# A change to a kernel

A Trainium2 kernel in Tile. Each change is traced through the code before it is run; then its result is given, and at the end why.

## The inputs

From the reference program:

~~~python
D_MODEL = 1024
BATCH = 1
SEQ = 2048
DEPTH = 1
W_RWKV = D_MODEL // 2
HD_RWKV = 64
H_RWKV = W_RWKV // HD_RWKV
LORA_DECAY = 32
LORA_ICLR = 32
LORA_GATE = 96
GN_EPS = 64e-5
W_GLA = D_MODEL - W_RWKV
DV_GLA = 128
H_GLA = W_GLA // DV_GLA
DK_GLA = DV_GLA // 2
LORA_GK = 16
GK_NORMALIZER = 16.0
GLA_CHUNK = 64
GLA_EPS = 1e-5
D_FF = ((8 * D_MODEL // 3 + 255) // 256) * 256
RMS_EPS = 1e-6
RWKV_SPLITS = (W_RWKV, W_RWKV, W_RWKV, LORA_DECAY, LORA_ICLR, LORA_GATE)
GLA_SPLITS = (H_GLA * DK_GLA, H_GLA * DK_GLA, W_GLA, W_GLA, LORA_GK)
D_RWKV_IN = sum(RWKV_SPLITS)
D_GLA_IN = sum(GLA_SPLITS)
D_IN = D_RWKV_IN + D_GLA_IN
kernel_name = "hymba_rwkv7_gla_swiglu"
_first_inputs = setup_inputs
_narrow_inputs = setup_inputs
~~~

The reference program's inputs, by name, type and shape:

~~~text
x: float32 [1, 2048, 1024]
rms1_g: float32 [1, 1024]
w_in: float32 [1, 1024, 3248]
mu_shift: float32 [1, 1696]
decay_base: float32 [1, 512]
decay_up: float32 [1, 32, 512]
iclr_base: float32 [1, 512]
iclr_up: float32 [1, 32, 512]
gate_up: float32 [1, 96, 512]
k_k: float32 [1, 512]
k_a: float32 [1, 512]
r_k: float32 [1, 8, 64]
lnx_w: float32 [1, 512]
lnx_b: float32 [1, 512]
gk_up: float32 [1, 16, 256]
gk_bias: float32 [1, 256]
gla_norm_g: float32 [1, 128]
w_out: float32 [1, 1024, 1024]
rms2_g: float32 [1, 1024]
ffn_gate: float32 [1, 1024, 2816]
ffn_up: float32 [1, 1024, 2816]
ffn_down: float32 [1, 2816, 1024]
final_g: float32 [1024]
~~~

## The kernel

This version passes the check below. Parts that the changes do not touch are left out, as marked.

~~~python
from contextlib import ExitStack
import heapq
import itertools
import math
import numpy as np
import concourse.bass as bass
import concourse.tile as tile
from concourse import mybir
F32 = mybir.dt.float32
F32R = mybir.dt.float32r
BF16 = mybir.dt.bfloat16
I32 = mybir.dt.int32
AF = mybir.ActivationFunctionType
ALU = mybir.AluOpType
PSUM = bass.MemoryType.PSUM
DRAM = bass.MemoryType.DRAM
D = 1024
KT = D // 128
D_FF = 2816
NF = D_FF // 128
BLK = 512
NCH = BLK // 64
NPR = BLK // 128
HP = 4
NZ = 26
CDEC = math.exp(-0.5)
RMS_EPS = 1e-6
GN_EPS = 64e-5
GLA_EPS = 1e-5
ZR, ZK, ZV, ZL, ZG, ZQ, ZKG, ZVG, ZOG = 0, 4, 8, 12, 13, 14, 16, 18, 22
V_MU, V_DB, V_IB, V_KK, V_KA, V_RK, V_LW, V_LB, V_GB, V_NG, V_G1 = 0, 14, 18, 22, 26, 30, 34, 38, 42, 44, 45
NV = 53
C_ID, C_MS, C_MI, C_CA, C_SEL, C_ONE, C_CEN, C_DEL = 0, 128, 192, 256, 384, 386, 514, 642
NC_ = 642 + 256
# ... lines 35 to 41 left out
    same = (p // 64)[:, None] == (p // 64)[None, :]
# ... lines 43 to 51 left out
class Order:
    HOP = 70.0
    AHEAD = 400.0
    def __init__(self, nc):
        self.nc = nc
        self.free = {}
        self.written, self.read = {}, {}
        self.old, self.tags = {}, {}
        self.done, self.locks = {}, {}
        self.at = 0
        self.f32r = self.ln = False
        self.live = {}
        self.n = 0
    def pool(self, p):
        return Slots(self, p)
    def cost(self, i):
# ... lines 68 to 151 left out
    def check(self):
        tags = {}
        for x, (tag, a, b, bufs) in self.live.items():
            if a is not None:
                tags.setdefault((tag, bufs), []).append((a, b, x))
        for (tag, bufs), l in tags.items():
            ev = sorted([(a, 1, x) for a, b, x in l] + [(b + 0.5, -1, x) for a, b, x in l])
            c, held = 0, []
            for _, d, x in ev:
                c += d
                held = held + [x] if d > 0 else [y for y in held if y != x]
                assert c <= bufs, (tag, bufs, held)
    def run(self, streams):
        q = [[0.0, n, name, gen, filler] for n, (name, gen, filler) in enumerate(streams)]
        waiting = {}
        while q:
# ... lines 168 to 183 left out
            elif isinstance(r, str):
# ... lines 185 to 187 left out
                else:
                    waiting.setdefault(r, []).append(s)
            elif r[0] == "set":
                t = max(s[0], end, pe if s[4] else 0.0)
# ... lines 192 to 196 left out
            elif r[0] == "lock":
                if self.locks.get(r[1]):
                    waiting.setdefault(("lock", r[1]), []).append(s)
                else:
                    self.locks[r[1]] = s[2]
# ... lines 202 to 215 left out
class Slots:
    def __init__(self, order, pool):
        self.order, self.pool = order, pool
    def tile(self, shape, dtype, name, tag=None, bufs=None):
        kw = {} if bufs is None else {"bufs": bufs}
        if tag is not None:
            kw["tag"] = tag
        t = self.pool.tile(shape, dtype, name=name, **kw)
        o = self.order
        key = (id(self.pool), tag or name)
        x = t.tensor.name
        l = o.tags.setdefault(key, [])
        if bufs:
            o.live[x] = [key[1], None, None, bufs]
            if len(l) >= bufs:
                p = l[-bufs]
                o.old[x] = lambda: max(o.written.get(p, (0.0,))[0], o.read.get(p, (0.0,))[0]) + o.HOP
        l.append(x)
        return t
class K:
    def __init__(self, tc, T, ins, out, mix_out=None):
        self.tc, self.nc, self.T, self.I, self.out = tc, tc.nc, T, ins, out
        self.mix_out = mix_out
    def build(self):
        tc, nc = self.tc, self.nc
        with ExitStack() as ctx:
            self.dram = ctx.enter_context(tc.tile_pool(name="dram", bufs=1, space=DRAM))
            self.mix = self.mix_out if self.mix_out is not None else \
                self.dram.tile([self.T // 128, 128, KT, 128], F32, name="mix")
            self.small = ctx.enter_context(tc.tile_pool(name="small", bufs=2))
            self.base = ctx.enter_context(tc.tile_pool(name="base", bufs=1))
            self.phase_a(ctx)
            self.phase_b()
    def rsqrt(self, x, n, name):
        y = self.small.tile([128, n], F32, name=name + "_y")
        t = self.small.tile([128, n], F32, name=name + "_t")
        self.newton(x, y, t)
        return y
    def newton(self, x, y, t):
        nc = self.nc
        nc.vector.tensor_scalar(out=y.bitcast(I32), in0=x.bitcast(I32), scalar1=-0.5, scalar2=float(0x5F3759DF),
                                op0=ALU.mult, op1=ALU.add)
        for _ in range(3):
            nc.vector.tensor_tensor(out=t, in0=y, in1=y, op=ALU.mult)
            nc.vector.scalar_tensor_tensor(out=t, in0=t, scalar=-0.5, in1=x, op0=ALU.mult, op1=ALU.mult)
            nc.vector.scalar_tensor_tensor(out=y, in0=t, scalar=1.5, in1=y, op0=ALU.add, op1=ALU.mult)
# ... lines 262 to 264 left out
    def row_rs(self, ss, keep=None):
        nc = self.nc
        x = self.small.tile([128, 1], F32, name="rn_x")
        nc.vector.tensor_tensor(out=x, in0=ss[:, 0:1], in1=ss[:, 1:2], op=ALU.add)
        nc.vector.tensor_scalar(out=x, in0=x, scalar1=1.0 / D, scalar2=RMS_EPS, op0=ALU.mult, op1=ALU.add)
        y = self.small.tile([128, 1], F32, name="rn_y") if keep is None else keep
        t = self.small.tile([128, 1], F32, name="rn_t")
# ... lines 272 to 277 left out
    def row_scale(self, x, junk, keep=None):
        nc = self.nc
        ss = self.small.tile([128, 2], F32, name="rn_ss")
        for i in range(2):
            nc.scalar.activation(out=junk, in_=x[:, i * 512:i * 512 + 512], func=AF.Square, accum_out=ss[:, i:i + 1])
        return self.row_rs(ss, keep)
    def phase_a(self, ctx):
        tc, nc, I = self.tc, self.nc, self.I
        self.ca = ca = ctx.enter_context(tc.tile_pool(name="ca", bufs=1))
        self.s = ctx.enter_context(tc.tile_pool(name="s", bufs=2))
        self.pp = ctx.enter_context(tc.tile_pool(name="pp", bufs=1, space=PSUM))
        self.hs = self.dram.tile([self.T, D], F32, name="hs")
        self.ssb = self.base.tile([128, self.T // 128, 2], F32, name="ssb")
        self.rsb = self.base.tile([128, self.T // 128], F32, name="rsb")
        self.g2 = self.base.tile([128, KT], F32, name="g2")
        self.n2, self.nb_, self.wf = {}, {}, []
        self.x0 = []
        for k in range(KT):
            x = self.s.tile([128, NPR, 128], F32, name="xk", **self.X0[k])
            nc.sync.dma_start(out=x, in_=self.xcols(0, k))
            self.x0.append(x)
        self.ident = self.base.tile([128, 128], F32, name="ident")
        nc.sync.dma_start(out=self.ident, in_=self.I["cst"][:, C_ID:C_ID + 128])
        nc.sync.dma_start(out=self.g2, in_=I["g2"])
        self.vec = vec = ca.tile([128, NV], F32, name="vec")
        nc.sync.dma_start(out=vec, in_=I["vec"])
        cst = ca.tile([128, C_ONE - 128 + 128], F32, name="cst")
        nc.sync.dma_start(out=cst[:, 0:C_ONE - 128], in_=I["cst"][:, 128:C_ONE])
        nc.sync.dma_start(out=cst[:, C_ONE - 128:], in_=I["cst"][:, C_CEN:C_CEN + 128])
        raw = self.s.tile([128, 128 + 256], F32, name="cst_raw", tag="ta", bufs=5)
# ... lines 308 to 312 left out
        self.dlt = ca.tile([128, 256], BF16, name="dlt")
        nc.scalar.copy(out=self.dlt, in_=raw[:, 128:])
        self.one = ca.tile([128, 128], F32R, name="one")
        nc.scalar.copy(out=self.one, in_=raw[:, 0:128])
        self.scn = ca.tile([128, NCH, 64], BF16, name="scn")
# ... lines 318 to 320 left out
        self.om = ca.tile([128, 14], F32, name="om")
        nc.vector.tensor_scalar(out=self.om, in0=vec[:, V_MU:V_MU + 14], scalar1=-1.0, scalar2=1.0,
                                op0=ALU.mult, op1=ALU.add)
        self.hv = ca.tile([128, NV], F32, name="hv")
        nc.vector.tensor_scalar(out=self.hv, in0=vec, scalar1=0.5, scalar2=None, op0=ALU.mult)
        self.oka = ca.tile([128, 4], F32, name="oka")
        nc.vector.tensor_scalar(out=self.oka, in0=self.hv[:, V_KA:V_KA + 4], scalar1=-1.0, scalar2=1.0,
                                op0=ALU.mult, op1=ALU.add)
        self.tu = ca.tile([128, 8, 64], F32, name="tu")
        nc.gpsimd.memset(self.tu, 0.0)
        self.cr = ca.tile([128, 14], F32, name="cr")
        nc.gpsimd.memset(self.cr, 0.0)
        self.S = []
        for hp in range(HP):
            pair = [ca.tile([128, 128], F32, name=f"S{hp}_{i}") for i in range(2)]
# ... lines 336 to 339 left out
        for j in range(2):
            t = ca.tile([128, 128], F32, name=f"SG{j}")
# ... lines 342 to 351 left out
    def stacks(self):
        nc = self.nc
        def stack(name, n, order):
            raw = self.s.tile([96, n], F32, name="wst_raw", tag="ta", bufs=5)
            for i in range(3):
                nc.sync.dma_start(out=raw[32 * i:32 * i + 32, :], in_=self.I[name])
            w = self.s.tile([96, n], F32R, name="w_" + name, bufs=1)
            nc.scalar.copy(out=w, in_=raw)
            lo = slice(32 * order, 32 * order + 32)
            nc.vector.tensor_tensor(out=w[lo, :], in0=raw[lo, :], in1=w[lo, :].bitcast(F32), op=ALU.subtract)
            return w
# ... lines 363 to 365 left out
        self.wg = self.ca.tile([96, 512], F32, name="wg")
        nc.sync.dma_start(out=self.wg, in_=self.I["gup"])
    SEQZ = [ZL, ZK, ZR, ZV, ZQ, ZKG, ZVG, ZK + 1, ZR + 1, ZV + 1, ZVG + 1, ZG, ZOG, ZK + 2, ZR + 2, ZV + 2, ZOG + 1,
            ZQ + 1, ZKG + 1, ZK + 3, ZR + 3, ZV + 3, ZVG + 2, ZVG + 3, ZOG + 2, ZOG + 3]
    SEQL = [ZL, ZK, ZR, ZV, ZQ, ZKG, ZVG, ZK + 1, ZR + 1, ZV + 1, ZVG + 1, ZK + 2, ZR + 2, ZV + 2, ZG, ZOG,
            ZK + 3, ZR + 3, ZV + 3, ZOG + 1, ZQ + 1, ZKG + 1, ZVG + 2, ZVG + 3, ZOG + 2, ZOG + 3]
    def streams(self):
        nb = self.T // BLK
        def each(f, m):
            for b in range(nb):
                for i in range(m):
                    yield from f(b, i)
        return [("b", each(self.stage_b, HP), False), ("a2", each(self.stage_a2, HP), False),
                ("e", self.evac(nb), False), ("w", self.weights(nb), False), ("x", self.rows(nb), False), ("p", self.prep_a(nb, 0), False), ("p", self.prep_a(nb, 1), False),
                ("a", each(self.stage_a, HP), False), ("g", each(self.gmix, 2), False),
                ("ow", self.out_w(nb), False), ("om", self.out_m(nb), False), ("oe", self.out_e(nb), False), ("fw", self.ffn_w(nb), False), ("np", self.prep_l(nb), False), ("nt", self.prep_t(nb), False),
                ("z", itertools.chain(self.zmm(nb), self.out_mm(nb)), True)]
    X0 = [dict(tag="xb", bufs=4)] * 4 + [dict(tag="gq", bufs=1), dict(tag="gkk", bufs=1)] + [dict(tag="gso", bufs=2)] * 2
    def xcols(self, b, k):
        xb = self.I["x"][b * BLK:(b + 1) * BLK, :].rearrange("(j p) d -> p j d", p=128)
        return xb[:, :, k * 128:(k + 1) * 128]
    def pt(self, tag, name, shape, bufs=1):
        return self.pp.tile(shape, F32, name=name, tag=tag, bufs=bufs)
    def zd(self, name, shape, i):
        return self.pt(f"zd{i % 2}", name, shape)
    def ma(self, name, shape):
        return self.pt("ma", name, shape, 2)
    def mb(self, name, shape):
        return self.pt("mb", name, shape)
    def mg(self, name, shape):
        return self.pt("mg", name, shape)
    def tz(self, name):
        return self.s.tile([128, BLK], F32, name=name, tag="tz", bufs=3)
    def ta(self, name):
        return self.s.tile([128, BLK], F32, name=name, tag="ta", bufs=5)
    def tb(self, name):
        return self.s.tile([128, BLK], F32, name=name, tag="tb", bufs=2)
    def tg(self, name):
        return self.s.tile([128, BLK], F32, name=name, tag="tg", bufs=2)
    def rms(self, ss):
        nc = self.nc
        s1 = self.small.tile([128, NPR], F32, name="ss1")
        nc.vector.tensor_reduce(out=s1, in_=ss, op=ALU.add, axis=mybir.AxisListType.X)
        nc.vector.tensor_scalar(out=s1, in0=s1, scalar1=1.0 / D, scalar2=RMS_EPS, op0=ALU.mult, op1=ALU.add)
        return self.rsqrt(s1, NPR, "rn0")
    def nstat0(self):
        nc = self.nc
        ss = self.small.tile([128, NPR, KT], F32, name="ss0", bufs=1)
# ... lines 414 to 423 left out
    def nstat(self, b):
        nc = self.nc
        ss = self.small.tile([128, NPR, 2], F32, name="ss", bufs=1)
        for j in range(NPR):
            for i in range(2):
                x = self.s.tile([128, 512], F32, name="x", tag="xb", bufs=4)
                r0 = b * BLK + j * 128
                nc.sync.dma_start(out=x, in_=self.I["x"][r0:r0 + 128, 512 * i:512 * i + 512])
                yield
                nc.scalar.activation(out=x, in_=x, func=AF.Square, accum_out=ss[:, j, i:i + 1])
                yield
        return self.rms(ss)
    def rows(self, nb):
        nc = self.nc
        self.xs, self.nhl = {}, {}
        for b in range(nb):
            if b:
                yield f"pt{b - 1}.{KT - 1}"
                yield f"pt{b - 1}.{KT - 2}"
                rs = yield from self.nstat(b)
            else:
                rs = self.nstat0()
                yield
            x = self.x0 if not b else []
            def load(k):
                t = self.s.tile([128, NPR, 128], F32, name="xk", tag="xb", bufs=4)
                nc.sync.dma_start(out=t, in_=self.xcols(b, k))
                x.append(t)
            if b:
                for k in range(4):
                    load(k)
                yield
            for k in range(KT):
                if k % 2:
                    for j in range(NPR):
                        nc.scalar.activation(out=x[k][:, j, :], in_=x[k][:, j, :], func=AF.Copy, scale=rs[:, j:j + 1])
                else:
                    nc.vector.tensor_tensor(out=x[k], in0=x[k], in1=rs.unsqueeze(2).to_broadcast([128, NPR, 128]),
                                            op=ALU.mult)
                self.xs[b, k] = x[k]
                yield ("set", f"xs{b}.{k}")
                if b and 2 < k < KT - 1:
                    yield f"pt{b}.{k - 3}"
                    load(k + 1)
                    yield
                if not b and k == 3:
                    self.stacks()
                    yield
    def prep_a(self, nb, odd):
        nc = self.nc
        for b in range(nb):
            for k in range(odd, KT, 2):
                yield f"xs{b}.{k}"
                x = self.xs.pop((b, k))
                if not odd:
                    if b:
                        yield f"zk{b - 1}.{k // 2}"
                    self.nhl[b, k] = [self.s.tile([128, 2, BLK], F32R, name=n, bufs=4) for n in ("nh", "nl")]
# ... lines 482 to 503 left out
    def weights(self, nb):
# ... lines 505 to 507 left out
        for b in range(nb):
            for i, ct in enumerate(self.SEQL if b == nb - 1 else self.SEQZ):
                src = self.I["win"][ct].rearrange("p (k c) -> p k c", k=KT)
                raws = []
                for h in range(2):
                    raw = self.s.tile([128, 4, 128], F32, name="w_raw", bufs=2)
# ... lines 514 to 519 left out
                whi = self.s.tile([128, KT, 128], F32R, name="w_hi", bufs=2)
                wlo = self.s.tile([128, KT, 128], F32R, name="w_lo", bufs=2)
# ... lines 522 to 573 left out
    def shift(self, ps, i, rows=128):
        nc = self.nc
        sh = self.s.tile([128, BLK + 1], F32, name="sh", bufs=1)
        nc.gpsimd.tensor_copy(out=sh[0:rows, 0:1], in_=self.cr[0:rows, i:i + 1])
        nc.scalar.activation(out=sh[0:rows, 1:], in_=ps[0:rows], func=AF.Copy,
                             scale=self.vec[0:rows, V_MU + i:V_MU + i + 1])
        yield
        nc.gpsimd.tensor_copy(out=self.cr[0:rows, i:i + 1], in_=sh[0:rows, BLK:BLK + 1])
        return sh
    def shifted(self, ps, i, o, rows=128):
        sh = yield from self.shift(ps, i, rows)
        self.nc.vector.scalar_tensor_tensor(out=o[0:rows], in0=ps[0:rows], scalar=self.om[0:rows, i:i + 1],
                                            in1=sh[0:rows, 0:BLK], op0=ALU.mult, op1=ALU.add)
    def lora_l(self, b, ps, used):
# ... lines 588 to 596 left out
        dw, da, dg = [self.s.tile([96, BLK], F32R, name=n, bufs=1) for n in ("dw", "da", "dg")]
        self.lo["dw", b], self.lo["da", b], self.lo["dg", b] = dw, da, dg
        for src, dst, same, lo in ((th[0:32], dw, 0, 2), (t1[32:64], da, 1, 2), (t1[64:96], dg, 2, 1)):
# ... lines 600 to 606 left out
    def lora_g(self, b, ps, used):
        nc = self.nc
        t2 = self.tz("lor")
        yield from self.shifted(ps, 13, t2, rows=96)
        yield used
        if b:
            yield f"b{b * HP - 1}"
        sg = self.lo["sg", b] = self.s.tile([96, BLK], F32, name="sg", bufs=1)
        nc.scalar.activation(out=sg, in_=t2[0:96], func=AF.Tanh, scale=0.5)
        yield
        nc.vector.tensor_scalar(out=sg, in0=sg, scalar1=0.5, scalar2=0.5, op0=ALU.mult, op1=ALU.add)
        yield ("set", f"g{b}")
    def rkv_z(self, b, ct, ps, used):
# ... lines 620 to 622 left out
        if ct == ZK + hp:
            if n > 1:
                yield f"a{n - 2}"
            o = self.s.tile([128, BLK], F32, name="k", bufs=2)
# ... lines 627 to 629 left out
        elif ct == ZR + hp:
            o = self.rkv[n][0] = self.s.tile([128, BLK], F32, name="r", bufs=2)
            yield from self.shifted(ps, hp, o)
            yield used
        else:
            sh = yield from self.shift(ps, 8 + hp)
            v = self.rkv[n][2] = self.s.tile([128, NPR, 2, 64], F32, name="v", bufs=2)
# ... lines 637 to 645 left out
    def decay_g(self, b, j):
# ... lines 647 to 669 left out
        pc = self.small.tile([128, NCH], F32, name="gpc", bufs=2)
        nc.gpsimd.tensor_copy(out=pc.unsqueeze(2), in_=c3(eb)[:, :, 63:64])
        self.dec = pc, eb, m
    def gla_z(self, b, ct, ps, used):
        nc, s = self.nc, self.s
        i = b * 2 + (ct - ZQ if ct < ZKG else ct - ZKG if ct < ZVG else (ct - ZVG) // 2 if ct < ZOG else (ct - ZOG) // 2)
        if ct < ZKG:
            if i:
                yield f"gm{i - 1}"
            q = s.tile([128, BLK], F32, name="gq", bufs=1)
# ... lines 680 to 682 left out
        elif ct < ZVG:
            k = s.tile([128, BLK], F32, name="gkk", bufs=1)
# ... lines 685 to 687 left out
        elif ct < ZOG:
            h = (ct - ZVG) % 2
            if not h:
                self.V = s.tile([128, 2, NPR, 128], F32, name="gV", bufs=1)
            V = self.V
# ... lines 693 to 705 left out
        else:
# ... lines 707 to 709 left out
            so = s.tile([128, BLK], F32, name="gso", bufs=2)
# ... lines 711 to 716 left out
    WRAW = [[("w_raw", 2)] * 2 + [("w_dup", 1), ("w_iup", 1), ("dw", 1), ("da", 1), ("k", 2), ("r", 2)],
            [("w_raw", 2)] * 2 + [("gq", 1), ("gkk", 1)] + [("gso", 2)] * 2 + [("tg", 2)] * 2]
    def jobs(self, nb):
        n, m = (nb - 1) * NPR, nb * NPR
        return [(t, 0, 0) for t in range(n)] + [(t, 1, 1) for t in range(m)] + [(t, 0, 2) for t in range(n, m)]
    def out_w(self, nb):
# ... lines 723 to 725 left out
        for x in range(3):
            raws = []
            for k in range(KT):
# ... lines 729 to 733 left out
                raw = self.s.tile([128, 512], F32, name="wo_raw", tag=tag, bufs=bufs)
# ... lines 735 to 740 left out
            def sub(k):
                h, l = self.wo[x, k]
                eng = nc.vector if k % 2 else nc.gpsimd
                eng.tensor_tensor(out=l, in0=raws[k], in1=h.bitcast(F32), op=ALU.subtract)
            for k in range(KT):
                if not k % 2:
                    if x < 2:
                        yield f"ok{k // 2}" if x else f"zk{b}.{k // 2}"
                        pair = [self.s.tile([128, 2, BLK], F32R, name="wo", tag=t, bufs=4) for t in ("nh", "nl")]
                    else:
                        pair = [self.bt("W2", "wo", [128, 2, BLK], F32R) for _ in range(1 if k == KT - 2 else 2)]
                        if k == KT - 2:
                            pair.append([self.s.tile([128, BLK], F32R, name="wo", tag="k", bufs=2) for _ in range(2)])
# ... lines 754 to 762 left out
    def out_m(self, nb):
# ... lines 764 to 767 left out
        for n, (t, _, _) in enumerate(self.jobs(nb)):
# ... lines 769 to 772 left out
            for i in range(2):
                raw = self.s.tile([128, 4, 128], F32, name="mraw", tag="xb", bufs=4)
# ... lines 775 to 780 left out
            mh, ml = [self.s.tile([128, KT, 128], F32R, name=m, tag=g, bufs=2) for m, g in (("mh", "w_hi"), ("ml", "w_lo"))]
# ... lines 782 to 807 left out
    def out_e(self, nb):
        nc = self.nc
        yield "evac"
        junk = self.s.tile([128, BLK], F32, name="osq", tag="dg", bufs=1)
        for n, (t, d, x) in enumerate(self.jobs(nb)):
            r = slice(t * 128, t * 128 + 128)
            c = slice(d * 512, d * 512 + 512)
            h = self.s.tile([128, 512], F32, name="hx", tag="tz", bufs=3)
# ... lines 816 to 826 left out
    def rscale(self, b):
        nc = self.nc
        bs = slice(b * NPR, b * NPR + NPR)
        s1, s2 = self.ssb[:, bs, 0], self.ssb[:, bs, 1]
        nc.vector.tensor_tensor(out=s1, in0=s1, in1=s2, op=ALU.add)
        nc.vector.tensor_scalar(out=s1, in0=s1, scalar1=1.0 / D, scalar2=RMS_EPS, op0=ALU.mult, op1=ALU.add)
        self.newton(s1, self.rsb[:, bs], s2)
# ... lines 834 to 874 left out
    def ffn_w(self, nb):
# ... lines 876 to 881 left out
        g = self.s.tile([128, D], F32, name="raw", tag="bk", bufs=1)
# ... lines 883 to 887 left out
        for i in range(2):
            yield from self.wsplit(g[:, i * 512:i * 512 + 512], "wg", nc.vector)
    def xload(self, half, k, i, n):
        r0 = half * 1024 + n * 512
        hb = self.hs[r0:r0 + 512, :].rearrange("(j p) d -> p j d", p=128)
        x = self.bt("xr", "hk", [128, 4, 128])
        kk = k + 4 * i
        self.nc.sync.dma_start(out=x, in_=hb[:, :, kk * 128:(kk + 1) * 128])
        return x
    def xturn(self, half, k, i, n, x, psum, cls):
        nc = self.nc
        b = half * 2 + n
# ... lines 900 to 920 left out
    def xsums(self, k):
        nc = self.nc
        X = {(i, n): self.X.pop((k, i, n)) for i in range(2) for n in range(2)}
        for c, o, a, b in (("T1", (0, 0), (0, 1), (0, 0)), ("T3", (0, 1), (1, 1), (0, 1)),
                           ("T2", (1, 1), (1, 1), (0, 0)), ("T4", (1, 0), (1, 0), (1, 1))):
            nc.gpsimd.tensor_tensor(out=X[o], in0=X[a], in1=X[b], op=ALU.subtract)
            yield None, None
            yield c, X[o]
    def xsplit(self, c, k, src):
        nc = self.nc
        if k < 2:
            h, l = [self.bt("n2", "n2", [128, 512], F32R) for _ in range(2)]
        else:
            hl = self.bt("n4", "n2", [128, 2, 512], F32R)
            h, l = hl[:, 0], hl[:, 1]
        nc.scalar.copy(out=h, in_=src)
        yield
        nc.vector.tensor_tensor(out=l, in0=src, in1=h.bitcast(F32), op=ALU.subtract)
        self.n2[c, k] = h, l
        yield
    def wsplit(self, src, name, eng):
        nc = self.nc
        hl = self.bt("W", name, [128, 2, 512], F32R)
        nc.scalar.copy(out=hl[:, 0], in_=src)
        yield
        eng.tensor_tensor(out=hl[:, 1], in0=src, in1=hl[:, 0].bitcast(F32), op=ALU.subtract)
        self.wf.append(hl)
        yield
    def stage_a(self, b, hp):
# ... lines 950 to 956 left out
        hs = slice(hp * 128, (hp + 1) * 128)
        Pm = s.tile([128, NCH, 65], F32, name="Pm", bufs=3)
        nc.gpsimd.memset(Pm[:, :, 0:1], 1.0)
        c3 = lambda ap: ap.rearrange("p (c t) -> p c t", t=64)
        p4 = lambda ap: ap.rearrange("p (a x t) -> p a x t", x=2, t=64)
        u = self.ma("u", [128, BLK])
        nc.tensor.matmul(out=u, lhsT=self.wd_s[:, hs], rhs=self.lo["dw", b], start=True, stop=True)
        u2 = self.ma("u", [128, BLK])
        nc.tensor.matmul(out=u2, lhsT=self.wa_s[:, hs], rhs=self.lo["da", b], start=True, stop=True)
# ... lines 966 to 985 left out
        rin = self.small.tile([128, NPR, 2], F32, name="rin")
# ... lines 987 to 1006 left out
        bk = s.tile([128, NPR, 4, 64], F32, name="bk", bufs=1)
# ... lines 1008 to 1011 left out
        art = s.tile([128, 4 * NPR + 1, 64], F32, name="ar", bufs=2)
# ... lines 1013 to 1020 left out
        uv = [s.tile([128, 2, 2, 128], F32, name="uv", bufs=4) for _ in range(2)]
# ... lines 1022 to 1031 left out
        e = s.tile([128, 2, NPR, 2, 64], F32, name="e", bufs=1)
        br = [s.tile([128, 4, 4, 64], F32, name="br", bufs=4) for _ in range(2)]
# ... lines 1034 to 1063 left out
        prh = self.s.tile([128, BLK], F32R, name="prh", tag="ta", bufs=5)
        prl = self.s.tile([128, BLK], F32R, name="prl", tag="ta", bufs=5)
        nc.scalar.copy(out=prh, in_=pr)
# ... lines 1067 to 1074 left out
        bv = s.tile([128, BLK], F32, name="bv", bufs=2)
# ... lines 1076 to 1080 left out
    def stage_a2(self, b, hp):
# ... lines 1082 to 1086 left out
        ed = s.tile([128, 32, 8], F32, name="ed", tag="lt", bufs=1)
# ... lines 1088 to 1092 left out
        ln = s.tile([128, 32, 32], F32, name="ln", bufs=1)
        nc.vector.transpose(out=ln, in_=ed.unsqueeze(2).to_broadcast([128, 32, 4, 8]))
        R = s.tile([128, NPR, 2, 2, 64], F32, name="R", bufs=2)
# ... lines 1096 to 1100 left out
        nc.scalar.copy(out=R[:, :, 0].rearrange("p a h d -> p a (h d)"), in_=atp)
        lm = s.tile([128, 32, 8], F32, name="lm", bufs=1)
        nc.gpsimd.tensor_copy(out=lm, in_=self.dlt.rearrange("p (k i) -> p k i", i=8))
        lt = s.tile([128, 32, 8], F32, name="lt", bufs=1)
# ... lines 1105 to 1121 left out
        ui = s.tile([128, 8, 32], F32, name="ui", tag="lt", bufs=1)
        nc.vector.transpose(out=ui.rearrange("p a (i x) -> p i x a", x=4), in_=lm.rearrange("p k i -> p i k"))
        W = s.tile([128, 8, 32], F32, name="W", tag="lm", bufs=1)
        nc.vector.transpose(out=W.rearrange("p a k -> p (a k)"), in_=ui.rearrange("p a k -> p (a k)"))
        yield 1500.0
        up = lambda par: slice(64 * par, 64 * par + 32)
        lw = lambda par: slice(64 * par + 32, 64 * par + 64)
        tu = self.tu
        ps = self.mb("zt", [128, 2, 8, 32])
# ... lines 1131 to 1150 left out
        X = R
# ... lines 1152 to 1166 left out
        ar = art[:, :4 * NPR].rearrange("p (a x) t -> p a x t", x=4)
        nc.scalar.copy(out=ar[:, :, 0:4:3, :], in_=wtp.rearrange("p a (x t) -> p a x t", x=2))
        self.ab[n_] = (Pm, ar, uv, X)
        yield ("set", f"x{n_}")
    def stage_b(self, b, hp):
# ... lines 1172 to 1175 left out
        Pm, ar, uv, X = self.ab.pop(n)
        br, bv = self.bb.pop(n)
        col = lambda base: self.vec[:, base + hp:base + hp + 1]
        hs = slice(hp * 128, (hp + 1) * 128)
        S = self.S[hp]
        y = self.tb("y").rearrange("p (a v) -> p a v", v=128)
        for c in range(NCH):
# ... lines 1183 to 1191 left out
            st = s.tile([128, 128], F32, name="st", bufs=1)
            nc.scalar.activation(out=st, in_=so, func=AF.Copy, scale=Pm[:, c, 64:65])
            yield
            nc.vector.tensor_tensor(out=uvc[q], in0=yp[q, c % 4], in1=X[q, j, 1].rearrange("p h v -> p (h v)"),
                                    op=ALU.add)
            yield
            for h in range(2):
                nc.tensor.matmul(out=ch[:, c % 4, h, :],
                                 lhsT=br[c // 4][:, c % 4, 2 * h:2 * h + 2, :].rearrange("p x t -> p (x t)"),
# ... lines 1201 to 1214 left out
                for x in range(2):
                    r = slice(64 - 64 * x, 128 - 64 * x)
                    nc.vector.tensor_tensor(out=yj[r], in0=yp[r, x:4:2, :], in1=yj[r], op=ALU.add)
            yield
        yield ("set", f"bc{n}")
        sq = self.pt("yp", "ysq", [128, BLK])
        nc.scalar.activation(out=sq, in_=y.rearrange("p a v -> p (a v)"), func=AF.Square)
        yield
        va = self.small.tile([128, 2 * NPR], F32, name="va")
# ... lines 1224 to 1237 left out
        gp = self.pt("ch", "gp", [128, BLK])
        nc.tensor.matmul(out=gp, lhsT=self.wg[:, hs], rhs=self.lo["sg", b], start=True, stop=True)
        yield
        nc.vector.scalar_tensor_tensor(out=bv, in0=ytp, scalar=col(V_LW), in1=bv, op0=ALU.mult, op1=ALU.add)
        m = yn
        p4 = lambda ap: ap.rearrange("p (a x t) -> p a x t", x=2, t=64)
        for par in range(2):
            nc.vector.scalar_tensor_tensor(out=p4(m)[:, :, par, :], in0=p4(bv)[:, :, 1 - par, :], scalar=col(V_LB),
                                           in1=p4(gp)[:, :, par, :], op0=ALU.add, op1=ALU.mult)
        yield
        self.store_mix(b, hp, m)
        yield ("set", f"b{n}")
    def store_mix(self, b, k, m):
        t0 = b * NPR
        self.nc.sync.dma_start(out=self.mix[t0:t0 + NPR, :, k, :].rearrange("j p c -> p j c"),
                               in_=m.rearrange("p (j c) -> p j c", c=128))
    def gmix(self, b, jj):
# ... lines 1255 to 1258 left out
        SG = self.SG[jj]
# ... lines 1260 to 1265 left out
        nc.scalar.copy(out=kt, in_=kp)
        yield ("unlock", "mg")
        yield
        SS = s.tile([128, NCH, 128], F32, name="gss", bufs=1)
# ... lines 1270 to 1272 left out
        for par in range(2):
# ... lines 1274 to 1281 left out
            if not par:
# ... lines 1283 to 1285 left out
                ps = d
            dps.append(ps)
        for c in range(NCH):
            st = s.tile([128, 128], F32, name="gst", bufs=1)
# ... lines 1290 to 1296 left out
        for h in range(2):
# ... lines 1298 to 1321 left out
            va = self.small.tile([128, NPR], F32, name="gva")
# ... lines 1323 to 1344 left out
    SEQ = {
# ... lines 1346 to 1349 left out
        "n2": [("Pm", 3)] * 3 + [("r", 2)] * 2 + [("v", 2)] * 2 + [("ta", 5)] * 5 + [("uv", 4)] * 4 + [("tb", 2)] * 2
              + [("bv", 2)] * 2 + [("gq", 1), ("gkk", 1)] + [("gso", 2)] * 2 + [("tg", 2)] * 2
              + [("sh", 1), ("sg", 1)],
        "xr": [("w_raw", 2)],
        "xf": [("dw", 1), ("da", 1), ("w_dup", 1), ("w_iup", 1)],
        "xg": [("gV", 1), ("ln", 1)],
        "S": [("xb", 4)],
        "C": [("tz", 3)] * 3 + [("dg", 1)] + [("k", 2)] * 2,
        "P8": [("ma", 2), ("mb", 1), ("mg", 1), ("zd0", 1), ("ma", 2), ("zd1", 1), ("ch", 1), ("yp", 1)],
        "h": [("xb", 4)] * 4 + [("tz", 3)] * 3 + [("dg", 1)],
        "sq": [("k", 2)],
        "xl": [("k", 2)],
        "hr": [("nh", 4)] * 4 + [("nl", 4)] * 4,
        "R12": [("e", 1), ("gss", 1)] + [("ar", 2)] * 2 + [("R", 2)] * 2 + [("gV", 1), ("ln", 1)] + [("w_hi", 2)] * 2
               + [("w_lo", 2)] * 2,
    }
    def bt(self, cls, name, shape, dtype=F32):
        seq = self.SEQ[cls]
        i = self.nb_[cls] = self.nb_.get(cls, -1) + 1
        tag, bufs = seq[i % len(seq)]
        return (self.pp if cls == "P8" else self.s).tile(shape, dtype, name=name, tag=tag, bufs=bufs)
    def phase_b(self):
        nc, I, T = self.nc, self.I, self.T
        self.hid = {(h, n): self.dram.tile([NF, 128, 512], F32, name=f"hid{h}_{n}")
                    for h in range(T // 1024) for n in range(2)}
        self.xd = self.dram.tile([KT // 2, 7, 128, 512], F32, name="xd")
        self.gbf, self.norms = None, []
        self.td = self.dram.tile([NF // 4, 4, 128, 2, 512], F32, name="td")
        for half in range(T // 1024):
            more = (half + 1) * 1024 < T
            self.up(half, more)
            self.load = iter([(k, i) for k in range(KT // 2) for i in range(7)]) if more else iter([])
            if more:
                for n in range(2):
                    self.down(half, n)
            else:
                self.down_s(half)
            for _ in self.load:
                raise AssertionError
    XN = ["X11", "X21", "X22", "T1", "T3", "T2", "T4"]
    def up(self, half, more):
        nc, I = self.nc, self.I
        for f in range(NF):
# ... lines 1393 to 1398 left out
            g1, g2, u1, u2 = [t[:, i * 512:i * 512 + 512] for t in (g, u) for i in range(2)]
            def split(src, name, eng=nc.vector):
                for _ in self.wsplit(src, name, eng):
                    pass
            if not self.first:
                split(g1, "wg")
                split(g2, "wg")
            self.first = []
            S = []
            def comb(a, b, op):
                t = self.bt("S", "S", [128, 512])
                nc.gpsimd.tensor_tensor(out=t, in0=a, in1=b, op=op)
                return t
            s1 = comb(u1, u2, ALU.add)
            s2 = comb(s1, g1, ALU.subtract)
            s3 = comb(g1, u1, ALU.subtract)
            s4 = comb(g2, s2, ALU.subtract)
            def prod(x):
                w = self.wf.pop(0)
                ps = self.bt("P8", "up", [128, 512])
                for k in range(KT // 2):
                    ks = slice(k * 128, (k + 1) * 128)
                    h, l = self.n2[x, k]
                    nc.tensor.matmul(out=ps, lhsT=w[:, 0, ks], rhs=h, start=(k == 0), stop=False)
                    nc.tensor.matmul(out=ps, lhsT=w[:, 0, ks], rhs=l, start=False, stop=False)
                    nc.tensor.matmul(out=ps, lhsT=w[:, 1, ks], rhs=h, start=False, stop=(k == KT // 2 - 1))
                return ps
            ct = lambda: self.bt("C", "C", [128, 512])
            def add(o, ps, b, op=ALU.add):
                nc.vector.tensor_tensor(out=o, in0=ps, in1=b, op=op)
# ... lines 1429 to 1431 left out
            nc.scalar.activation(out=b, in_=b, func=AF.Silu)
            split(s2, "ws", nc.gpsimd)
            add(a, prod("T2"), a)
            split(s3, "ws", nc.gpsimd)
            c = ct()
            add(c, prod("T3"), a)
            split(s1, "ws", nc.gpsimd)
            p5 = prod("T1")
            add(a, p5, a)
            d = ct()
            add(d, p5, c)
            split(s4, "ws", nc.gpsimd)
            add(a, prod("X22"), a)
# ... lines 1445 to 1469 left out
    def down(self, half, n):
        nc, I = self.nc, self.I
        r0 = half * 1024 + n * 512
        if self.gbf is None:
            self.gbf = self.s.tile([128, D], F32, name="gbf", tag="bk", bufs=1)
            nc.sync.dma_start(out=self.gbf, in_=I["gf"].partition_broadcast(128))
        P = [self.bt("P8", "dn", [128, 512]) for _ in range(8)]
        for f in range(NF):
# ... lines 1478 to 1495 left out
            for t in range(4):
                ts = slice(t * 128, t * 128 + 128)
                for d in range(2):
                    ds = slice(d * 512, d * 512 + 512)
                    ps = P[2 * t + d]
                    nc.tensor.matmul(out=ps, lhsT=hh[:, ts], rhs=wh[:, ds], start=(f == 0), stop=False)
                    nc.tensor.matmul(out=ps, lhsT=hh[:, ts], rhs=wl[:, ds], start=False, stop=False)
                    nc.tensor.matmul(out=ps, lhsT=hl[:, ts], rhs=wh[:, ds], start=False, stop=(f == NF - 1))
            if f > 1:
                for _ in range(1):
# ... lines 1506 to 1522 left out
    def down_s(self, half):
        nc, I = self.nc, self.I
        r0 = half * 1024
        NG = NF // 4
        hid = [[self.hid[half, n][:, :, :][0:NG * 4].rearrange("(g a b) p c -> g b p a c", a=2, b=2)[:, b]
                for b in range(2)] for n in range(2)]
        wd = I["wd"][0:NG * 512, :].rearrange("(g a b p) c -> g b p a c", a=2, b=2, p=128)
        acc = [[self.bt("n2", "acc", [128, 512]) for _ in range(7)] for _ in range(4)]
        rows = lambda n, t: slice(r0 + n * 512 + t * 128, r0 + n * 512 + t * 128 + 128)
        def split(src, cls, eng):
            h, l = [self.bt(cls, "sp", [128, 2, 512], F32R) for _ in range(2)]
            nc.scalar.copy(out=h, in_=src)
            eng.tensor_tensor(out=l, in0=src, in1=h.bitcast(F32), op=ALU.subtract)
            return [(h[:, a], l[:, a]) for a in range(2)]
        pool = nc.gpsimd.tensor_tensor
        for g in range(NG):
            def load(n, b):
                t = self.bt("hr", "hr", [128, 2, 512])
                nc.sync.dma_start(out=t, in_=hid[n][b][g])
                return t
            def weight(b, d, eng):
                raw = self.bt("raw", "raw", [128, 2, 512])
                src = self.td[g, d] if b is None else wd[g, b][:, :, d * 512:d * 512 + 512]
                nc.sync.dma_start(out=raw, in_=src)
                return split(raw, "R12", eng)
            if not g:
                a11 = [self.bt("xr", "hr", [128, 512]) for _ in range(2)]
                x = []
                for a in range(2):
                    nc.sync.dma_start(out=a11[a], in_=hid[0][0][g][:, a])
                    h, l = [self.bt("xf", "hh", [128, 512], F32R) for _ in range(2)]
                    nc.scalar.copy(out=h, in_=a11[a])
                    nc.vector.tensor_tensor(out=l, in0=a11[a], in1=h.bitcast(F32), op=ALU.subtract)
                    x.append((h, l))
            else:
                t11 = load(0, 0)
                a11 = [t11[:, a] for a in range(2)]
                x = split(t11, "R12", nc.vector)
            a12, a21, a22 = load(0, 1), load(1, 0), load(1, 1)
            s1, s2 = [self.bt("hr", "hs", [128, 2, 512]) for _ in range(2)]
            def product(i, x, w):
                for t in range(4):
                    ts = slice(t * 128, t * 128 + 128)
                    ps = self.bt("P8", "dn", [128, 512])
                    for a in range(2):
                        (hh, hl), (wh, wl) = x[a], w[a]
                        nc.tensor.matmul(out=ps, lhsT=hh[:, ts], rhs=wh, start=(a == 0), stop=False)
                        nc.tensor.matmul(out=ps, lhsT=hh[:, ts], rhs=wl, start=False, stop=False)
                        nc.tensor.matmul(out=ps, lhsT=hl[:, ts], rhs=wh, start=False, stop=(a == 1))
                    o = acc[t][i]
                    if g:
                        nc.vector.tensor_tensor(out=o, in0=ps, in1=o, op=ALU.add)
                    elif i in self.RES:
                        n, d = self.RES[i]
                        nc.sync.dma_start(out=o, in_=self.hs[rows(n, t), d * 512:d * 512 + 512])
                        nc.vector.tensor_tensor(out=o, in0=ps, in1=o, op=ALU.add)
                    else:
                        nc.scalar.copy(out=o, in_=ps)
            pool(out=s1, in0=a21, in1=a22, op=ALU.add)
            product(0, x, weight(0, 0, nc.vector))
            for a in range(2):
                pool(out=s2[:, a], in0=s1[:, a], in1=a11[a], op=ALU.subtract)
            product(1, split(a12, "R12", nc.vector), weight(1, 0, nc.vector))
            product(2, split(s2, "R12", nc.vector), weight(None, 1, nc.gpsimd))
            for a in range(2):
                pool(out=a21[:, a], in0=a11[a], in1=a21[:, a], op=ALU.subtract)
            product(3, split(a21, "R12", nc.vector), weight(None, 2, nc.gpsimd))
            product(4, split(s1, "R12", nc.vector), weight(None, 0, nc.gpsimd))
            pool(out=a12, in0=a12, in1=s2, op=ALU.subtract)
            product(5, split(a12, "R12", nc.vector), weight(1, 1, nc.gpsimd))
            product(6, split(a22, "R12", nc.vector), weight(None, 3, nc.gpsimd))
        xs, ws = [], []
        for n in range(2):
            t = self.bt("hr", "hr", [128, 2, 512])
            nc.sync.dma_start(out=t, in_=self.hid[half, n][NG * 4:NF].rearrange("a p c -> p a c"))
            xs.append(split(t, "R12", nc.vector))
        for a in range(2):
            raw = self.bt("raw", "raw", [128, D])
            f = NG * 4 + a
            nc.sync.dma_start(out=raw, in_=I["wd"][f * 128:(f + 1) * 128, :])
            h, l = [self.bt("R12", "wd", [128, D], F32R) for _ in range(2)]
            nc.scalar.copy(out=h, in_=raw)
            nc.vector.tensor_tensor(out=l, in0=raw, in1=h.bitcast(F32), op=ALU.subtract)
            ws.append((h, l))
        for t in range(4):
            p1, p2, p6, p7, p5, p3, p4 = acc[t]
            r = self.bt("h", "h", [128, 512])
            nc.sync.dma_start(out=r, in_=self.hs[rows(1, t), 512:1024])
            pool(out=r, in0=r, in1=p5, op=ALU.add)
            def add(eng, o, a, b):
                eng.tensor_tensor(out=o, in0=a, in1=b, op=ALU.add)
            add(nc.vector, p2, p1, p2)
            add(nc.vector, p6, p1, p6)
            add(nc.vector, p7, p6, p7)
            add(nc.vector, p5, p6, p5)
            add(nc.gpsimd, p3, p5, p3)
            add(nc.vector, p4, p7, p4)
            add(nc.gpsimd, r, p7, r)
            C = [[p2, p3], [p4, r]]
            ss = self.small.tile([128, 2, 2], F32, name="dn_ss")
            y = self.small.tile([128, 2], F32, name="dn_y")
            for n in range(2):
                ts = slice(t * 128, t * 128 + 128)
                for d in range(2):
                    ds = slice(d * 512, d * 512 + 512)
                    ps = self.bt("P8", "dn", [128, 512])
                    for a in range(2):
                        (hh, hl), (wh, wl) = xs[n][a], ws[a]
                        nc.tensor.matmul(out=ps, lhsT=hh[:, ts], rhs=wh[:, ds], start=(a == 0), stop=False)
                        nc.tensor.matmul(out=ps, lhsT=hh[:, ts], rhs=wl[:, ds], start=False, stop=False)
                        nc.tensor.matmul(out=ps, lhsT=hl[:, ts], rhs=wh[:, ds], start=False, stop=(a == 1))
                    c = C[n][d]
# ... lines 1635 to 1641 left out
            for n in range(2):
                for d in range(2):
                    ds = slice(d * 512, d * 512 + 512)
                    c = C[n][d]
                    nc.vector.scalar_tensor_tensor(out=c, in0=c, scalar=y[:, n:n + 1], in1=self.gbf[:, ds],
                                                   op0=ALU.mult, op1=ALU.mult)
                    nc.sync.dma_start(out=self.out[rows(n, t), ds], in_=c)
    RES = {1: (0, 0), 5: (0, 1), 6: (1, 0)}
    def last_norm(self, r0, P, last):
        nc = self.nc
        rt = slice(r0, r0 + 128)
        H = [self.bt("h", "h", [128, 512]) for _ in range(2)]
        for d in range(2):
            ds = slice(d * 512, d * 512 + 512)
            if last or not d:
                nc.sync.dma_start(out=H[d], in_=self.hs[rt, ds])
                nc.vector.tensor_tensor(out=H[d], in0=P[d], in1=H[d], op=ALU.add)
            else:
                nc.scalar.copy(out=H[d], in_=P[d])
        def norm():
            ss = self.small.tile([128, 2], F32, name="rn_ss")
            for d in range(2):
                if d and not last:
                    x = self.bt("sq", "hx", [128, 512])
                    nc.sync.dma_start(out=x, in_=self.hs[rt, 512:1024])
                    nc.gpsimd.tensor_tensor(out=H[d], in0=H[d], in1=x, op=ALU.add)
                nc.scalar.activation(out=self.bt("sq", "sq", [128, 512]), in_=H[d], func=AF.Square,
# ... lines 1669 to 1677 left out
        else:
            self.norms.append(norm)
def layout(inp):
    a = {k: np.asarray(v) for k, v in inp.items()}
    x = a["x"][0]
    w = a["w_in"][0]
    tiles = []
    def cols(*rng):
        t = np.zeros((D, 128), np.float32)
        o = 0
        for lo, n in rng:
            t[:, o:o + n] = w[:, lo:lo + n]
            o += n
        tiles.append(t)
    for i in range(12):
        cols((i * 128, 128))
# ... lines 1694 to 1719 left out
def kernel(x, rms1_g, w_in, mu_shift, decay_base, decay_up, iclr_base, iclr_up, gate_up, k_k, k_a, r_k,
# ... lines 1721 to 1729 left out
    ins = {n: nc.dram_tensor("in_" + n, v.shape, mybir.dt.from_np(v.dtype), kind="ExternalInput").ap()
           for n, v in arrays.items()}
    T = arrays["x"].shape[0]
    out = nc.dram_tensor("out_0", (T, D), F32, kind="ExternalOutput").ap()
# ... lines 1734 to 1738 left out
~~~

## The check

Each version is built for the chip and then run in the instruction-level simulator with its race detector on. The run must end, and the outputs must be finite and agree with the reference within bounds. A version can fail by a data race, a semaphore race, a deadlock, NaN or inf, wrong values, a read of memory that it has not written, or a refusal by the build. The simulator fills memory that was never written with NaN and refuses most reads of bytes that still belong to an earlier tile. Tile gives a tile its slot at its first write; tiles of one tag take their slots in the order in which the code first writes them, while other ready work may be reordered; a deadlock over slots is found when the kernel is built.

## Change 1, to the kernel above

~~~diff
--- before.py
+++ after.py
@@ -1194,7 +1194,7 @@
             yield
             nc.vector.tensor_tensor(out=uvc[q], in0=yp[q, c % 4], in1=X[q, j, 1].rearrange("p h v -> p (h v)"),
                                     op=ALU.add)
-            yield
+            yield 600.0
             for h in range(2):
                 nc.tensor.matmul(out=ch[:, c % 4, h, :],
                                  lhsT=br[c // 4][:, c % 4, 2 * h:2 * h + 2, :].rearrange("p x t -> p (x t)"),
@@ -1215,7 +1215,7 @@
                 for x in range(2):
                     r = slice(64 - 64 * x, 128 - 64 * x)
                     nc.vector.tensor_tensor(out=yj[r], in0=yp[r, x:4:2, :], in1=yj[r], op=ALU.add)
-            yield
+            yield 600.0
         yield ("set", f"bc{n}")
         sq = self.pt("yp", "ysq", [128, BLK])
         nc.scalar.activation(out=sq, in_=y.rearrange("p a v -> p (a v)"), func=AF.Square)
@@ -1359,6 +1359,7 @@
         "h": [("xb", 4)] * 4 + [("tz", 3)] * 3 + [("dg", 1)],
         "sq": [("k", 2)],
         "xl": [("k", 2)],
+        "x8": [("dw", 1), ("da", 1), ("w_dup", 1), ("w_iup", 1)] + [("xb", 4)] * 4,
         "hr": [("nh", 4)] * 4 + [("nl", 4)] * 4,
         "R12": [("e", 1), ("gss", 1)] + [("ar", 2)] * 2 + [("R", 2)] * 2 + [("gV", 1), ("ln", 1)] + [("w_hi", 2)] * 2
                + [("w_lo", 2)] * 2,
@@ -1578,47 +1579,59 @@
                         nc.vector.tensor_tensor(out=o, in0=ps, in1=o, op=ALU.add)
                     else:
                         nc.scalar.copy(out=o, in_=ps)
+                    if g == NG - 1:
+                        p1, p2, p6, p7, p5, p3, p4 = acc[t]
+                        add = lambda eng, o, a: eng.tensor_tensor(out=o, in0=o, in1=a, op=ALU.add)
+                        if i == 1:
+                            add(nc.gpsimd, p2, p1)
+                        elif i == 2:
+                            add(nc.gpsimd, p6, p1)
+                        elif i == 3:
+                            add(nc.gpsimd, p7, p6)
+                        elif i == 4:
+                            nc.sync.dma_start(out=p1, in_=self.hs[rows(1, t), 512:1024])
+                            add(nc.gpsimd, p1, p5)
+                            add(nc.vector, p5, p6)
+                            add(nc.gpsimd, p1, p7)
+                        elif i == 5:
+                            add(nc.gpsimd, p3, p5)
+                        elif i == 6:
+                            add(nc.vector, p4, p7)
             pool(out=s1, in0=a21, in1=a22, op=ALU.add)
             product(0, x, weight(0, 0, nc.vector))
             for a in range(2):
                 pool(out=s2[:, a], in0=s1[:, a], in1=a11[a], op=ALU.subtract)
             product(1, split(a12, "R12", nc.vector), weight(1, 0, nc.vector))
             product(2, split(s2, "R12", nc.vector), weight(None, 1, nc.gpsimd))
+            if g == NG - 1:
+                xs, ws = [], []
+                for n in range(2):
+                    xs.append([])
+                    for a in range(2):
+                        t = self.bt("xr", "hr", [128, 512])
+                        nc.sync.dma_start(out=t, in_=self.hid[half, n][NG * 4 + a])
+                        h, l = [self.bt("x8", "hh", [128, 512], F32R) for _ in range(2)]
+                        nc.scalar.copy(out=h, in_=t)
+                        nc.vector.tensor_tensor(out=l, in0=t, in1=h.bitcast(F32), op=ALU.subtract)
+                        xs[n].append((h, l))
+                for a in range(2):
+                    raw = self.bt("raw", "raw", [128, D])
+                    f = NG * 4 + a
+                    nc.sync.dma_start(out=raw, in_=I["wd"][f * 128:(f + 1) * 128, :])
+                    h, l = [self.bt("R12", "wd", [128, D], F32R) for _ in range(2)]
+                    nc.scalar.copy(out=h, in_=raw)
+                    nc.vector.tensor_tensor(out=l, in0=raw, in1=h.bitcast(F32), op=ALU.subtract)
+                    ws.append((h, l))
             for a in range(2):
                 pool(out=a21[:, a], in0=a11[a], in1=a21[:, a], op=ALU.subtract)
-            product(3, split(a21, "R12", nc.vector), weight(None, 2, nc.gpsimd))
+            product(3, split(a21, "R12", nc.vector), weight(None, 2, nc.vector if g == NG - 1 else nc.gpsimd))
             product(4, split(s1, "R12", nc.vector), weight(None, 0, nc.gpsimd))
             pool(out=a12, in0=a12, in1=s2, op=ALU.subtract)
             product(5, split(a12, "R12", nc.vector), weight(1, 1, nc.gpsimd))
             product(6, split(a22, "R12", nc.vector), weight(None, 3, nc.gpsimd))
-        xs, ws = [], []
-        for n in range(2):
-            t = self.bt("hr", "hr", [128, 2, 512])
-            nc.sync.dma_start(out=t, in_=self.hid[half, n][NG * 4:NF].rearrange("a p c -> p a c"))
-            xs.append(split(t, "R12", nc.vector))
-        for a in range(2):
-            raw = self.bt("raw", "raw", [128, D])
-            f = NG * 4 + a
-            nc.sync.dma_start(out=raw, in_=I["wd"][f * 128:(f + 1) * 128, :])
-            h, l = [self.bt("R12", "wd", [128, D], F32R) for _ in range(2)]
-            nc.scalar.copy(out=h, in_=raw)
-            nc.vector.tensor_tensor(out=l, in0=raw, in1=h.bitcast(F32), op=ALU.subtract)
-            ws.append((h, l))
         for t in range(4):
             p1, p2, p6, p7, p5, p3, p4 = acc[t]
-            r = self.bt("h", "h", [128, 512])
-            nc.sync.dma_start(out=r, in_=self.hs[rows(1, t), 512:1024])
-            pool(out=r, in0=r, in1=p5, op=ALU.add)
-            def add(eng, o, a, b):
-                eng.tensor_tensor(out=o, in0=a, in1=b, op=ALU.add)
-            add(nc.vector, p2, p1, p2)
-            add(nc.vector, p6, p1, p6)
-            add(nc.vector, p7, p6, p7)
-            add(nc.vector, p5, p6, p5)
-            add(nc.gpsimd, p3, p5, p3)
-            add(nc.vector, p4, p7, p4)
-            add(nc.gpsimd, r, p7, r)
-            C = [[p2, p3], [p4, r]]
+            C = [[p2, p3], [p4, p1]]
             ss = self.small.tile([128, 2, 2], F32, name="dn_ss")
             y = self.small.tile([128, 2], F32, name="dn_y")
             for n in range(2):
~~~

### Trace

1. The diff, hunk by hunk.
 - `stage_b`: two bare `yield` become `yield 600.0`, inside and at the end of the chunk loop (banks `ch`, `yp`; tiles `uv`, `y`).
 - `SEQ`: new class `x8`, eight entries over `dw`, `da`, `w_dup`, `w_iup` and four `xb`.
 - `product`: at `g == NG - 1`, combinations of the `acc[t]` tiles, with `p1` refilled from `self.hs`.
 - `down_s`: loading and splitting of `xs` and `ws` moves from after the `g` loop to between products 2 and 3 of the last `g`. `xs` uses `xr` and `x8`; `ws` uses `raw` and `R12`.
 - Product 3's weight subtraction goes to `nc.vector` in the last `g`.
 - The tail drops `r` and its adds; `C` becomes `[[p2, p3], [p4, p1]]`.

2. Is a float a legal yield? `stage_a2` already has `yield 1500.0`, so the runner takes floats. The pause moves the emission point of later instructions, and `run` and `take` are partly left out. The hunk adds or removes no instruction. In the printed text the matmul still comes after the add that writes `uvc[q]`, and data dependences are tracked by Tile. Nothing printed breaks; the effect on interleaving cannot be computed from the printed lines.

3. Do the moved combinations keep the values? The unpacking gives i=0 p1, 1 p2, 2 p6, 3 p7, 4 p5, 5 p3, 6 p4. NG = 22 // 4 = 5, so the last g is 4 and the `if g:` branch has added `ps` into `o` first.
 - i=1: p2 += p1. i=2: p6 += p1. i=3: p7 += p6.
 - i=4: p1 is overwritten by `hs`, then p1 += p5 with the raw p5, then p5 += p6, then p1 += p7.
 - i=5: p3 += p5. i=6: p4 += p7.
 The old r was hs + p5 + (p1+p6+p7), and the new p1 is the same. The last readers of the old p1, at i=1 and i=2, precede the DMA in code, so the write-after-read is tracked. Values are the same up to summation order.

4. Engine legality: the new GpSimd adds take `acc` tiles from class `n2`, all opened through `self.s`, which is SBUF. No PSUM operand reaches GpSimd. The DMA writes `[128, 512]` fp32 from a `[128, 512]` slice of `hs`. Legal.

5. Names and scopes: `xs`, `ws`, `t`, `h`, `l`, `raw` and `f` are locals of `down_s`, while `product` has its own `t`, `x`, `w`. `xs[n][a]` is a pair `(h, l)` of `[128, 512]`, which the tail unpacks in `(hh, hl), (wh, wl) = xs[n][a], ws[a]`. `self.hid[half, n][NG * 4 + a]` selects slab 20 or 21 of 22. Shapes and indices agree.

6. `x8` slots: 2 × 2 × 2 = 8 tiles of 2048 bytes for eight entries, so one pass with no wrap. The tags `dw`, `da`, `w_dup` and `w_iup` were last held through `xf` by the g=0 splits, whose last reader is product 0 of g=0. The `xb` slots come from `S` and `h` work that precedes; the tail no longer asks for `h` in its printed lines. Lines 1635 to 1641 are left out. `xr` is two slots of `w_raw` for four short-lived tiles, each free after its copy and subtract. This class closes.

7. `R12` slots. The list is
 0 `e`, 1 `gss`, 2 and 3 `ar`, 4 and 5 `R`, 6 `gV`, 7 `ln`, 8 and 9 `w_hi`, 10 and 11 `w_lo`: twelve entries, twelve slots. Does anything ask for an entry while its tile is still needed?
 - Usage at g=0: product 0 takes 2 (its x comes from `xf`), and products 1 to 6 take 4 each: 26.
 - g=1, 2, 3: 28 each, 84 in all; total 110.
 - g=4, products 0, 1, 2: 12; total 122. If the class starts at 0 here, 122 mod 12 = 2.
 - `ws`: four tiles at 2, 3, 4, 5, meaning both slots of `ar` and both of `R`.
 - product 3: `split(a21)` 6, 7; weight 8, 9.
 - product 4: `split(s1)` 10, 11; weight 0, 1.
 - product 5: `split(a12)` 2, 3; weight 4, 5.
 Product 5 wraps exactly onto the `ws` tiles. `ws[0]` and `ws[1]` are last read by the tail matmuls `rhs=wh[:, ds]` and `rhs=wl[:, ds]`, written after product 6. So `nc.scalar.copy(out=h, in_=src)` of `split(a12)` needs an `ar` slot, and both belong to `ws[0]` until the tail has run.

8. Does the start offset matter? `down` and other lines that could use `R12` are partly left out. The distance from the first `ws` tile to product 5's first is 4 + 4 + 4 = 12 at any offset. At an even offset, both slots of each paired tag, or the whole of each single-slot tag, among the four entries are `ws` tiles. At an odd offset the four consecutive entries still contain either one complete two-slot tag or single-slot tags, and product 5 asks for all four entries. At least one request cannot be met whatever the offset.

9. Could reordering run the tail matmuls first and free `ws`? They write `self.bt("P8", "dn", [128, 512])`. `P8` has eight entries. Product 5 takes four and product 6 the other four, and the tail's t=0 takes the same four entries as product 5. Tiles of one tag are first written in code order, so the t=0 tail tiles come after product 5's tiles in those tags. Product 5's matmuls need both splits of step 7. The t=0 tail also reads `ws[0]` and `ws[1]`, so neither can be released before it. The cycle is: product 5's split waits for release of `ws`, release waits for the tail matmuls, their PSUM tiles wait for product 5's, and those wait for the split. No schedule leaves it.

10. Did the old order have this wait? `xs` and `ws` together took 4 + 4 = 8 entries after product 6, and the tail asked for no further `R12` entry in its printed lines, so no wrap met a live tile. Moving `xs` to `x8` removed four of these, but `ws` now has 16 requests after it.

11. `raw` class: its list is in the left-out lines 1346 to 1349. The two moved requests are short-lived, each read by a copy and a subtract only, and no held tile results from the move. Product 3's subtraction on `nc.vector` has SBUF operands only, so it is legal.

12. Weighing: values, shapes, engines, `x8` and `xr` close. The `R12` wrap in the last `g` is certain on every schedule and is met while slots are being allocated, before any output can be compared. The forecast is a deadlock over slots, reported when the kernel is built.

Verdict before the run: it deadlocks (chance of passing: 3 in 100).

### Result

The version deadlocked.

~~~text
DeadlockException: Deadlock detected!
Tile sp_24571 (needed by I-24573, InstTensorCopy from kernel.py::1535) is waiting for a slot of tag 'ar' of pool 's' (bufs=2); all of that tag's slots are held by wd_24454, wd_24455.
Tile sp_24577 (needed by I-24579, InstTensorCopy from kernel.py::1535) is waiting for a slot of tag 'R' of pool 's' (bufs=2); all of that tag's slots are held by wd_24460, wd_24461.
Tile dn_24861 (needed by I-24862, InstMatmult from kernel.py::1644) is waiting for a slot of tag 'zd1' of pool 'pp' (bufs=1); all of that tag's slots are held by dn_24737.
If the tiles on a line above must be live at the same time, raise bufs= for their tag or give some of them another tag.
  line 1747, in kernel: with tile.TileContext(nc) as tc:
~~~

## Trying a fix

Step 7 found it: `sp_24571` waits on `ar` behind `wd_24454` and `wd_24455`, `sp_24577` on `R` behind `wd_24460` and `wd_24461`; `dn_24861`, on `zd1` behind `dn_24737`, closes step 9's cycle. After `ws`, at most eight `R12` requests may follow; splitting `ws` after product 4 leaves exactly eight.

~~~diff
--- before.py
+++ after.py
@@ -1615,4 +1615,9 @@
                         nc.vector.tensor_tensor(out=l, in0=t, in1=h.bitcast(F32), op=ALU.subtract)
                         xs[n].append((h, l))
+            for a in range(2):
+                pool(out=a21[:, a], in0=a11[a], in1=a21[:, a], op=ALU.subtract)
+            product(3, split(a21, "R12", nc.vector), weight(None, 2, nc.vector if g == NG - 1 else nc.gpsimd))
+            product(4, split(s1, "R12", nc.vector), weight(None, 0, nc.gpsimd))
+            if g == NG - 1:
                 for a in range(2):
                     raw = self.bt("raw", "raw", [128, D])
@@ -1623,8 +1628,4 @@
                     nc.vector.tensor_tensor(out=l, in0=raw, in1=h.bitcast(F32), op=ALU.subtract)
                     ws.append((h, l))
-            for a in range(2):
-                pool(out=a21[:, a], in0=a11[a], in1=a21[:, a], op=ALU.subtract)
-            product(3, split(a21, "R12", nc.vector), weight(None, 2, nc.vector if g == NG - 1 else nc.gpsimd))
-            product(4, split(s1, "R12", nc.vector), weight(None, 0, nc.gpsimd))
             pool(out=a12, in0=a12, in1=s2, op=ALU.subtract)
             product(5, split(a12, "R12", nc.vector), weight(1, 1, nc.gpsimd))
~~~

The four `ws` tiles, product 5's four and product 6's four fill the twelve `R12` entries once, and the printed tail asks for none, so no request meets a live `wd` tile. The `ws` requests themselves reuse entries of product 2, whose readers come earlier. No tag or size changes. The margin is zero, so a left-out `R12` request would break it. A fault hidden behind the deadlock, in the moved sums or the 600.0 pauses, remains the main risk. Chance of passing: 87 in 100.

The patched version passed the check.

The run confirms that the wrap of `R12` onto `ws` was the fault: with `ws` split after product 4 the build and the simulator's check pass. It cures the fault for the check, though the patched version was not run on a chip. It gives up the `ws` loads and splits ahead of products 3 and 4; the `xs` part stays early. The pauses and moved sums passed with the rest and were not tested alone. One clause of the try is wrong: the line on `zd1` is not the wait that step 9 names, a tail tile behind product 5's. Counting tiles and instructions on from `sp_24571`, products 5 and 6 end at 24662, so `dn_24737` and `dn_24861` are both tail tiles; step 9's cycle through the t=0 tail tiles stands without that line.

## Why change 1 failed

The rule, from the message: a tile waits until a slot of its tag is free. Where no other slot of the tag is free, tiles dealt from a rotating list must have had their last reader before the list comes round to them, unless that reader can run without the tile that waits. Before the change `ws` came after product 6 and no printed `R12` request followed it, so the list never came round to a live tile.

On a chip. The build stops while the instructions are being ordered, so no program exists and nothing reaches a chip.

The trace in hindsight. The forecast was right, by the true cause. Step 7 decided it: its 122, offset 2 and the `ar` and `R` wrap recount correctly and match the tags and holders in the message. Step 9 correctly closed the escape by reordering. Steps 2, 6 and 11 left parts open on left-out lines (`run`, the tail, the `raw` list); the patched version keeps the pauses, the `x8` class and the `xs` loads and passes, so the check finds no fault in them there. Step 10 rightly names what protected the old order.

To carry over. When a long-lived load is moved earlier in a kernel that deals slots from a rotating list, count the requests of that list between its first write and its last reader. If they reach the list's length, check whether the slots it wraps onto are still held.
